# A change to a kernel

A Trainium2 kernel in raw Bass. Each change is traced through the code before it is run; then its result is given, and at the end why.

## The inputs

From the reference program:

~~~python
D_MODEL = 1024
BATCH = 1
SEQ = 512
DEPTH = 1
SSD_HEADDIM = 64
SSD_HEADS = 24
SSD_INNER = SSD_HEADS * SSD_HEADDIM
SSD_GROUPS = 4
SSD_STATE = 128
SSD_CONV = 5
SSD_CHUNK = 128
SSD_BC = 2 * SSD_GROUPS * SSD_STATE
XBC_DIM = SSD_INNER + SSD_BC
S5_GROUP = 16
S5_WIDTH = 768
S5_GROUPS = S5_WIDTH // S5_GROUP
S5_STATE = 64
N_BRANCHES = 2
IN_COLS = SSD_INNER + XBC_DIM + 2 * SSD_HEADS + S5_WIDTH + N_BRANCHES * D_MODEL
SPLITS = (SSD_INNER, SSD_INNER + XBC_DIM, SSD_INNER + XBC_DIM + 2 * SSD_HEADS,
          SSD_INNER + XBC_DIM + 2 * SSD_HEADS + S5_WIDTH)
N_EXPERTS = 16
EXPERT_FF = 2816
CAPACITY_FACTOR = 2
DEEPNORM_ALPHA = (2.0 * DEPTH) ** 0.25
DEEPNORM_BETA = (8.0 * DEPTH) ** -0.25
LN_EPS = 1e-5
RMS_EPS = 1e-5
F32 = jnp.float32
kernel_name = "hybrid_ssd_s5_ec_moe_deepnorm"
~~~

The reference program's inputs, by name, type and shape:

~~~text
x: float32 [1, 512, 1024]
w_in: float32 [1, 1024, 6960]
conv_w: float32 [1, 5, 2560]
conv_b: float32 [1, 2560]
ssd_a_log_f: float32 [1, 24]
ssd_a_log_b: float32 [1, 24]
ssd_dt_bias_f: float32 [1, 24]
ssd_dt_bias_b: float32 [1, 24]
ssd_d: float32 [1, 24]
ssd_norm_g: float32 [1, 1536]
w_out_ssd: float32 [1, 1536, 1024]
s5_a_re_f: float32 [1, 48, 64]
s5_a_im_f: float32 [1, 48, 64]
s5_log_step_f: float32 [1, 48]
s5_a_re_b: float32 [1, 48, 64]
s5_a_im_b: float32 [1, 48, 64]
s5_log_step_b: float32 [1, 48]
s5_b_re: float32 [1, 48, 64, 16]
s5_b_im: float32 [1, 48, 64, 16]
s5_c_re: float32 [1, 48, 16, 64]
s5_c_im: float32 [1, 48, 16, 64]
s5_d: float32 [1, 768]
w_glu_a: float32 [1, 768, 1024]
w_glu_b: float32 [1, 768, 1024]
w_o: float32 [1, 1024, 1024]
ln1_g: float32 [1, 1024]
ln1_b: float32 [1, 1024]
w_router: float32 [1, 1024, 16]
w_e1: float32 [1, 16, 1024, 2816]
w_e3: float32 [1, 16, 1024, 2816]
w_e2: float32 [1, 16, 2816, 1024]
ln2_g: float32 [1, 1024]
ln2_b: float32 [1, 1024]
~~~

## The kernel

This version passes the check below. Parts that the changes do not touch are left out, as marked.

~~~python
from contextlib import ExitStack
import numpy as np
import concourse.bass as bass
from concourse import mybir
F32 = mybir.dt.float32
ALU = mybir.AluOpType
ACT = mybir.ActivationFunctionType
AX = mybir.AxisListType
P = 128
D_MODEL, SEQ = 1024, 512
KT = D_MODEL // P
TT = SEQ // P
HEADS, HEADDIM, GROUPS = 24, 64, 4
HG = HEADS // GROUPS
GI = HG * HEADDIM
INNER = HEADS * HEADDIM
XBC = INNER + 2 * GROUPS * P
CONV = 5
S5_W, S5_K, S5_P = 768, 16, 64
S5_G = S5_W // S5_K
GP = S5_G // 2
T = 4
NC = SEQ // T
PARAMS = 24
QB = 4
NQ = GP // QB
FINE = 16
COL_Z, COL_XBC = 0, INNER
COL_DT = COL_XBC + XBC
COL_U = COL_DT + 2 * HEADS
COL_GA = COL_U + S5_W
COL_GB = COL_GA + D_MODEL
EXPERTS, FF = 16, 2816
CAP = 2 * SEQ // EXPERTS
PAIRS = EXPERTS // 2
BANKS = [(512 * i, min(512, FF - 512 * i)) for i in range(6)]
ROW_BLOCKS = KT // 2
BLOCKS = len(BANKS)
LANDINGS = 12
U_SLICES = (0, 1, 4, 6)
ALPHA = 2.0 ** 0.25
EPS = 1e-5
TWO_PI = 2 * np.pi
PI_1 = 6.28125
PI_2 = float(np.float32(np.floor((TWO_PI - PI_1) * 2 ** 22) / 2 ** 22))
PI_3 = float(np.float32(TWO_PI - PI_1 - PI_2))
ROUND = 12582912.0
PI_LIM = 3.1415925
class Space:
    def __init__(self, arena, at, end):
        self.arena, self.at, self.end = arena, at, end
    def take(self, *shape, parts=P):
        n = int(np.prod(shape))
        v = self.arena[0:parts, self.at:self.at + n]
        self.at += n
        assert self.at <= self.end, (self.at, self.end)
        if len(shape) > 1:
            names = "abcdef"[:len(shape)]
            v = v.rearrange(f"p ({' '.join(names)}) -> p {' '.join(names)}", **dict(zip(names, shape)))
        return v
class Steps:
    def __init__(self, eng, sem):
        self.eng, self.sem, self.n = eng, sem, 0
    def done(self, ins):
        ins.then_inc(self.sem, 1)
        self.n += 1
        return ins
    def wait(self):
        self.eng.wait_ge(self.sem, self.n)
    def link(self, ins):
        self.done(ins)
        self.wait()
# ... lines 73 to 90 left out
def expert_groups():
    return [g for p in range(PAIRS) for g in [(w, p, j) for w in range(2) for j in range(ROW_BLOCKS)] + [(2, p, j) for j in range(BLOCKS)]]
def ring_places(sizes, start, end, aside):
    at, places, behind = start, [], []
    for u, n in enumerate(sizes):
# ... lines 96 to 105 left out
def encoder(nc, A, out):
    SL = weight_slices()
    GROUPS_E = expert_groups()
    group_at = {g: i for i, g in enumerate(GROUPS_E)}
    unit_size = [2 * FF if g[0] < 2 else BANKS[g[2]][1] // P * D_MODEL for g in GROUPS_E for e in range(2)]
# ... lines 111 to 124 left out
    with ExitStack() as ctx:
        WORDS = 57040
        arena = ctx.enter_context(nc.sbuf_tensor("arena", [P, WORDS], F32))
        ps = ctx.enter_context(nc.psum_tensor("ps", [P, 8, 512], F32))
        def sem(name):
            return ctx.enter_context(nc.semaphore(name))
        C = Space(arena, 0, 2440)
        ident, eps_col = C.take(P), C.take(1)
# ... lines 133 to 154 left out
        S = Space(arena, R.at, s5_end)
        x_nat = S.take(TT, D_MODEL)
# ... lines 157 to 188 left out
        S = Space(arena, R.at, top)
        xs = S.take(TT, INNER)
        bn = S.take(TT, GROUPS * P)
        bT, cT = S.take(GROUPS, SEQ), S.take(GROUPS, SEQ)
        zg_odd, zg_even = S.take(TT, GI), S.take(TT, GI)
        zg = (zg_even, zg_odd)
        ty5 = Space(arena, S.at - TT * GI, top).take(S5_W // P, SEQ)
        st = S.take(2, 2, TT - 1, GI)
        xw = S.take(2, GI)
        ty = S.take(5, GI)
        rms = S.take(2, 4)
        S2 = Space(arena, S.at, top)
        xraw = S2.take(4, SEQ + CONV - 1)
        cacc = S2.take(4, SEQ)
        xc = S2.take(4, SEQ)
        S = Space(arena, S.at, top)
        dmat, emat, gmat = S.take(2, HG, P), S.take(HG, P), S.take(2, HG, P)
        S = Space(arena, S2.at - 4 * SEQ, top)
        rhs_f, rhs_b = S.take(HG, P), S.take(HG, P)
        bc_prod = S.take(SEQ)
        S = Space(arena, late_at, top)
        small_at = S.at
        mix = S.take(TT, D_MODEL)
        mixT = S.take(2, KT, P)
        mix_end = S.at
        aside_at = S.at
        x_res = S.take(TT, D_MODEL)
# ... lines 216 to 221 stand in the diff
        sg_u = S.take(TT, 512)
        tmix = S.take(512)
        m_bank = ((0, 2, 3, 4), (1, 5, 6, 7))
        def x_bank(c, j):
            return 0 if c == TT - 1 and j else 1
        o_bank = ((3, 4), (6, 7))
        acc = x_res
        ASIDE = 7
        unit_place, unit_behind = ring_places(unit_size, ring_at, WORDS, {ASIDE: aside_at})
        S = Space(arena, small_at, mix_end)
        slot_no = S.take(CAP)
        aff, slotv = S.take(TT, EXPERTS), S.take(TT, EXPERTS)
        S3 = Space(arena, S.at, small_at + D_MODEL)
        logit, ex_t = S3.take(TT, EXPERTS), S3.take(TT, EXPERTS)
        sm = S3.take(3, TT)
        top64 = S3.take(2, CAP, parts=EXPERTS)
        threshold = S3.take(1, parts=EXPERTS)
        work = S3.take(2 * P, parts=EXPERTS)
        ones_l, m_le_l = S3.take(P), S3.take(P)
        over = Space(arena, S3.at, mix_end).take(TT, 2, EXPERTS)
        hid = S.take(FF)
        sel, selg = S.take(TT, 2, CAP), S.take(TT, 2, CAP)
        selgT = S.take(TT, P)
        xin = S.take(KT, P)
        ye = hT.rearrange("p a b -> p (a b)")
        names = """b_loaded params_loaded broadcasts_loaded consts_ready xT_ps xT_copied vec_ps u_ps u_copied u_stored u_loaded
        dt_ps dt_abs dt_exp dt_ln da_ready seg_ps seg_exp ls_filled step_exp lr_ready tanh_done theta_ready
        sin_done v_ready w_ready rot_angle rot_sin rot_ready gate_ps gate_copied g_stored sg_loaded bd_ready
        toep_ps toep_built toep_stored toep_loaded wT_ps wT_copied F_ps F_read par_ready conv_tap sel_built
        tab_ready X_ready y5_ps y5_copied y5_stored yT5_loaded ysT_ready slice_used dve_step act_step
        pool_step m_cleared maps_cleared xbc_ps xbc_raw conv_done silu_done nat_ps nat_copied z_ps z_silu
        xw_ready st_ps carried cb_ps segm_ps segm_exp mats_ready dmat_ready bc_ready g_ready yd_ps y_read gate_ready rms_sqrt
        yn_ready yt_ps yt_copied mix_ps mix_sig mix_read glu_done mix_ready mixT_ps mixT_copied wo_ps wo_read
# ... lines 255 to 261 stand in the diff
        slice_loaded = [sem(f"slice_loaded_{i}") for i in range(NW)]
        unit_loaded = [sem(f"unit_loaded_{i}") for i in range(LANDINGS)]
        s = type("Sems", (), sems)
        w_rows = {n: w_dram[n] for n in w_dram}
        group_released, n_used = {}, 0
        for g in GROUPS_E:
            which, p, j = g
            if which < 2 and j == ROW_BLOCKS - 1:
                group_released[g] = (s.up_ps, 6 * (2 * p + which + 1))
            elif which == 2 and j == BLOCKS - 1:
                group_released[g] = (s.y_ps, 2 * (p + 1))
            else:
                n_used += 1
                group_released[g] = (s.group_used, n_used)
        block = ctx.enter_context(nc.Block())
        @block.sync
        def _(sp):
            for c in range(TT):
                sp.dma_start(x_nat[:, c], A["x"][0][P * c:P * c + P]).then_inc(x_loaded[c], 16)
            def released(i):
                if i < FIRST_GATE:
                    return (s.u_ps, U_SLICES[i + 1]) if i < 3 else (s.dt_ps, 1)
                if i < FIRST_XBC:
                    return s.gate_ps, TT * (i - FIRST_GATE + 1)
                if i < FIRST_Z:
                    return s.xbc_ps, 4 * (i - FIRST_XBC + 1)
# ... lines 288 to 293 left out
            def slices(i0, i1):
                for i in range(i0, i1):
                    name, k0, nk, c0, w = SL[i]
                    if i >= NW:
                        sp.wait_ge(*released(i - NW))
                    src = w_rows[name].rearrange("(k p) n -> p k n", p=P)[:, k0:k0 + nk, c0:c0 + w]
                    sp.dma_start(wring[:, i % NW, 0:nk, 0:w], src).then_inc(slice_loaded[i % NW], 16)
            def toeplitz_blocks(q):
                sp.wait_ge(s.toep_built, q + 1)
                sp.dma_start(toep_dram.rearrange("(g j) w -> j g w", j=2 * S5_K)[:, QB * q:QB * q + QB, :],
                             toep.rearrange("p g i k -> p g (i k)")).then_inc(s.toep_stored, 16)
                sp.wait_ge(s.toep_stored, 16 * (q + 1))
                for b in range(2):
                    for t in range(T):
# ... lines 308 to 310 left out
                        sp.dma_start(M[r0:r0 + S5_K, QB * q:QB * q + QB, b * T * S5_K:(b + 1) * T * S5_K], src).then_inc(s.toep_loaded, 16)
            def y_to_dram(q):
                sp.wait_ge(s.y5_copied, q + 1)
                for b in range(2):
                    for t in range(T):
                        r0 = b * T * S5_K + t * S5_K
                        dst = y_dram.rearrange("(g b k) t c -> b t k g c", b=2, k=S5_K)[b, t, :, QB * q:QB * q + QB, :]
                        sp.dma_start(dst, y5[r0:r0 + S5_K].rearrange("p (g c) -> p g c", g=QB)).then_inc(s.y5_stored, 16)
            slices(0, FIRST_GATE + 1)
            sp.dma_start(w_r[:, 0], A["w_router"][0].rearrange("(k p) e -> p k e", p=P)).then_inc(s.wr_loaded, 16)
            sp.wait_ge(s.u_stored, 16 * (S5_W // P))
            for b in range(2):
                for t in range(T):
                    r0 = b * T * S5_K + t * S5_K
                    sp.dma_start(U[r0:r0 + S5_K], u_dram.rearrange("(g b j) s c -> b s j g c", b=2, j=S5_K)[b, t]).then_inc(s.u_loaded, 16)
            slices(FIRST_GATE + 1, FIRST_GATE + 2)
            sp.wait_ge(s.m_cleared, 1)
# ... lines 328 to 337 left out
            sp.wait_ge(s.gate_ready, (GROUPS - 1) * TT)
            sp.wait_ge(s.y5_stored, 16 * 2 * T * NQ)
            sp.dma_start(ty5, y_dram.rearrange("(n p) t c -> p n (t c)", p=P)).then_inc(s.yT5_loaded, 16)
            slices(FIRST_MIX + 1, FIRST_MIX + 2)
            sp.wait_ge(s.yt_copied, 3 * GROUPS * TT)
            sp.wait_ge(s.g_stored, 16 * GATES)
            for half in range(2):
                for j in range(2):
                    sp.dma_start(sg[:, half, j], g_dram[2 * half + j]).then_inc(s.sg_loaded, 16)
            slices(FIRST_MIX + 2, len(SL))
            sp.wait_ge(s.mix_ps, 1)
            sp.dma_start(x_res, A["x"][0].rearrange("(t p) d -> p t d", p=P)).then_inc(s.xres_loaded, 16)
            for i, name in enumerate(("ln1_g", "ln1_b")):
                sp.dma_start(lnrow[:, i, :], A[name][0].partition_broadcast(P)).then_inc(s.ln_loaded, 16)
            w_e = [A["w_e1"][0], A["w_e3"][0], A["w_e2"][0]]
            sp.wait_ge(s.mix_ready, 2 * TT)
            for u, n_ in enumerate(unit_size):
                which, p, j = GROUPS_E[u // 2]
                w = w_e[which][2 * p + u % 2]
                rows = (256 * j, 2) if which < 2 else (BANKS[j][0], BANKS[j][1] // P)
                src = w[rows[0]:rows[0] + P * rows[1]].rearrange("(p k) d -> p (k d)", k=rows[1])
                if u == ASIDE:
                    sp.wait_ge(s.h_ready, TT)
                elif unit_place[u] + n_ > W0 - router_words and unit_behind[u] is None:
                    sp.wait_ge(s.wo_ps, 2 * TT)
                    sp.wait_ge(s.max_ready, TT)
                freed = [v for v in (unit_behind[u], u - LANDINGS) if v is not None and v >= 0]
                if freed:
                    sp.wait_ge(*group_released[GROUPS_E[max(freed) // 2]])
                sp.dma_start(arena[:, unit_place[u]:unit_place[u] + n_], src).then_inc(unit_loaded[u % LANDINGS], 16)
            for c in range(TT):
                sp.wait_ge(*((s.ln2_ready, c + 1) if c < TT - 1 else (s.ln2_last, 1)))
                sp.dma_start(out[0][P * c:P * c + P], acc[:, c, :]).then_inc(s.out_stored, 16)
            sp.wait_ge(s.out_stored, 16 * TT)
        def state_maps(eng, n, tmp, q):
            if q >= 1:
                eng.wait_ge(s.bd_ready, q)
            gs = slice(QB * q, QB * q + QB)
            tmp = [x.rearrange("p (g i k) -> p g i k", g=QB, k=S5_K) for x in tmp]
            for d in range(2):
                powers = pt[:, 1, :, 0, gs, 1:] if d == 0 else pt[:, 0, :, 1, gs, 0:T]
                b_re, b_im = (mid2(bbar[:, d, r, gs, :], T) for r in range(2))
                p_re, p_im = (last(powers[:, r], S5_K) for r in range(2))
                o = [wc[:, :, d, r, :].rearrange("p g (i k) -> p g i k", k=S5_K) for r in range(2)]
                for t, (x, y) in enumerate(((p_re, b_re), (p_im, b_im), (p_re, b_im), (p_im, b_re))):
                    n.done(eng.tensor_tensor(tmp[t], x, y, ALU.mult))
                n.wait()
                n.done(eng.tensor_tensor(o[0], tmp[0], tmp[1], ALU.subtract))
                ins = eng.tensor_tensor(o[1], tmp[2], tmp[3], ALU.add)
                if d == 0:
                    n.link(ins)
                else:
                    ins.then_inc(s.w_ready, 1)
                    eng.wait_ge(s.w_ready, q + 1)
                    n.wait()
        @block.gpsimd
        def _(pool):
            n = Steps(pool, s.pool_step)
            n.link(pool.memset(ones, 1.0))
            pool.memset(eps_col, EPS).then_inc(s.consts_ready, 1)
            for m, step, op in ((ident, 1, ALU.is_equal), (m_le, 1, ALU.is_ge), (m_gt, -1, ALU.is_gt), (m_ge, -1, ALU.is_ge), (m_lt, 1, ALU.is_gt)):
# ... lines 399 to 407 left out
            def rotated(out, x, y, ready=None):
# ... lines 409 to 417 left out
                n.wait()
                n.done(pool.tensor_tensor(out[0], out[0], t[0], ALU.subtract))
                ins = pool.tensor_tensor(out[1], out[1], t[1], ALU.add)
                if ready is None:
                    n.link(ins)
                else:
                    ins.then_inc(ready, 1)
                    n.wait()
# ... lines 426 to 447 left out
            powers(fine, 0)
            powers(coarse, FINE.bit_length() - 1)
            for q in range(NQ):
                for d in range(2):
                    tables(q, d)
                    pool.wait_ge(s.tab_ready, 2 * q + d + 1)
                if q + 1 < NQ:
                    maps_tmp = pool_tmp.rearrange("p a b -> p (a b)").rearrange("p (i c) -> p i c", i=4)
                    state_maps(pool, n, [maps_tmp[:, i, :] for i in range(4)], q + 1)
            pool.wait_ge(s.nat_ps, 12)
            for i in range(GROUPS * TT):
                g, c = divmod(i, TT)
                f, b = slice(HG * g, HG * g + HG), slice(HEADS + HG * g, HEADS + HG * g + HG)
                if c == 0:
                    pool.wait_ge(s.silu_done, 17 + g)
                    if g >= 1:
                        pool.wait_ge(s.cb_ps, i)
                    pool.tensor_tensor(bc_prod, bT[:, g, :], cT[:, g, :], ALU.mult).then_inc(s.bc_ready, 1)
                if i >= 1:
                    pool.wait_ge(s.segm_ps, i)
                pool.tensor_tensor(rhs_f, first(m_le, HG), last(da[:, c, f], P), ALU.mult)
                pool.tensor_tensor(rhs_b, first(m_ge, HG), last(da[:, c, b], P), ALU.mult).then_inc(s.mats_ready, 1)
            pool.wait_ge(s.mixT_ps, 2)
            n.link(pool.memset(ones_l, 1.0))
            pool.affine_select(out=m_le_l, in_=ones_l, pattern=[[1, P]], compare_op=ALU.is_ge, fill=0.0, base=0,
                               channel_multiplier=-1).then_inc(s.late_consts, 1)
            pool.iota(slot_no, pattern=[[1, CAP]], base=1, channel_multiplier=0,
                      allow_small_or_imprecise_dtypes=True).then_inc(s.late_consts, 1)
            pool.wait_ge(s.ln_loaded, 64)
            for c in range(TT - 1):
                pool.wait_ge(s.ln2_scaled, c + 1)
                pool.tensor_tensor(acc[:, c, :], acc[:, c, :], lnrow[:, 1, :], ALU.add).then_inc(s.ln2_ready, 1)
        @block.scalar
        def _(act):
            n = Steps(act, s.act_step)
            def f(out, in_, func, **kw):
                return act.activation(out, in_, func, **kw)
            for d, side in enumerate("fb"):
                act.dma_start(par_raw[:, 3 * d, :], A["s5_a_re_" + side][0].rearrange("(g b) p -> g (b p)", b=2)).then_inc(s.params_loaded, 16)
                act.dma_start(par_raw[:, 3 * d + 1, :], A["s5_a_im_" + side][0].rearrange("(g b) p -> g (b p)", b=2)).then_inc(s.params_loaded, 16)
                act.dma_start(ls_raw[:, d, :], A["s5_log_step_" + side][0].rearrange("(g b) -> g b", b=2)).then_inc(s.params_loaded, 16)
            for r, name in enumerate(("s5_c_re", "s5_c_im")):
                for q in range(GP // 8):
                    for b in range(2):
                        act.dma_start(c_nat[:, q, r, b * S5_P:(b + 1) * S5_P],
                                       A[name][0].rearrange("(g b) k p -> b g k p", b=2)[b, 8 * q:8 * q + 8]).then_inc(s.params_loaded, 16)
            act.dma_start(vec_a[0:100], A["conv_w"][0].rearrange("k (t p) -> (k t) p", p=P)).then_inc(s.params_loaded, 16)
            act.dma_start(vec_a[100:120], A["conv_b"][0].rearrange("(t p) -> t p", p=P)).then_inc(s.params_loaded, 16)
            r0 = 0
            for name, rows in (("ssd_norm_g", INNER // P), ("ln1_g", KT), ("ln1_b", KT)):
                act.dma_start(vec_b[r0:r0 + rows], A[name][0].rearrange("(t p) -> t p", p=P)).then_inc(s.params_loaded, 16)
                r0 += rows
            act.dma_start(vec_d, A["s5_d"][0].rearrange("(g j) -> g j", j=2 * S5_K)).then_inc(s.params_loaded, 16)
            for d, side in enumerate("fb"):
                c = slice(d * HEADS, (d + 1) * HEADS)
                act.dma_start(dt_bias[:, c], A["ssd_dt_bias_" + side][0].partition_broadcast(P)).then_inc(s.broadcasts_loaded, 16)
                act.dma_start(a_neg[:, c], A["ssd_a_log_" + side][0].partition_broadcast(P)).then_inc(s.broadcasts_loaded, 16)
            act.dma_start(d_row, A["ssd_d"][0].partition_broadcast(P)).then_inc(s.broadcasts_loaded, 16)
            for r, name in enumerate(("s5_b_re", "s5_b_im")):
                act.dma_start(b_raw[:, r], A[name][0].rearrange("(g b) p k -> (b p) g k", b=2)).then_inc(s.b_loaded, 16)
# ... lines 508 to 510 left out
            f(small[:, 3], small[:, 1], ACT.Tanh, scale=0.5).then_inc(s.tanh_done, 1)
            act.wait_ge(s.theta_ready, 1)
            f(small[:, 5], small[:, 4], ACT.Sin)
            f(small[:, 6], small[:, 4], ACT.Sin, scale=0.5).then_inc(s.sin_done, 1)
            for c in range(S5_W // P):
                act.wait_ge(s.u_ps, c + 1)
                f(uT[:, c, :].rearrange("p (s c) -> p c s", s=T), ps[:, c % 2, :].rearrange("p (c s) -> p c s", s=T),
                  ACT.Copy).then_inc(s.u_copied, 1)
                act.wait_ge(s.u_copied, c + 1)
                act.dma_start(u_dram[P * c:P * (c + 1)], uT[:, c, :].rearrange("p (s c) -> p s c", s=T)).then_inc(s.u_stored, 16)
                if c == 3:
                    act.wait_ge(s.rot_angle, 1)
                    f(rot_flat[1], ang, ACT.Sin)
                    f(ang_half, ang, ACT.Sin, scale=0.5).then_inc(s.rot_sin, 1)
            act.wait_ge(s.dt_abs, 1)
            f(w_end[:, :, :], w_end[:, :, :], ACT.Exp, scale=-1.0).then_inc(s.dt_exp, 1)
            act.wait_ge(s.dt_exp, 1)
            f(w_end[:, :, :], w_end[:, :, :], ACT.Ln, bias=ones[:, 0:1]).then_inc(s.dt_ln, 1)
            act.wait_ge(s.broadcasts_loaded, 80)
            f(a_neg, a_neg, ACT.Exp).then_inc(s.dt_ln, 1)
            def block_diagonal(q):
# ... lines 532 to 539 left out
                for b in range(2):
                    p, c = slice(64 * b, 64 * b + 64), slice(64 * b, 64 * b + 64)
                    for d in range(2):
                        i0 = S5_K if d == 0 else 0
                        f(vbd[p, q % 2, :, d, :, c], vc[p, q % 2, :, d, :, i0:i0 + 64], ACT.Copy)
                        f(wbd[p, :, d, :, c], wc[p, :, d, :, :], ACT.Copy)
                        r = f(bpad[p, :, d, :, S5_K * b:S5_K * b + S5_K],
                              bbar[p, d, :, QB * q:QB * q + QB, :].rearrange("p r g k -> p g r k"), ACT.Copy)
# ... lines 548 to 560 left out
            n.done(f(logit_rows.rearrange("p r e -> p (r e)"), ps[:, 7, 0:2 * EXPERTS], ACT.Copy))
# ... lines 562 to 574 left out
            for q in range(NQ):
                for j in range(QB):
# ... lines 577 to 580 left out
                    f(wT[:, i % 2].rearrange("p a b -> p (a b)"), ps[:, 5 + i % 2, :], ACT.Copy).then_inc(s.wT_copied, 1)
# ... lines 582 to 588 left out
            for b in range(XBC // 512 + 1):
                for j in range(4):
                    i = 4 * b + j
                    if i < 20:
# ... lines 593 to 595 left out
                        f(xraw[:, j, 2:2 + SEQ], ps[:, i % 2, :], ACT.Copy).then_inc(s.xbc_raw, 1)
                for j in range(4):
                    i = 4 * (b - 1) + j
                    if 0 <= i < 16:
# ... lines 600 to 602 left out
                        f(dst, src, ACT.Copy).then_inc(s.nat_copied, 1)
# ... lines 604 to 624 left out
            def dt_matrix(i):
# ... lines 626 to 628 left out
                for j in range(HG):
                    h0 = HG * g + j
                    r = f(dmat[:, i % 2, j, :], m_gt, ACT.Identity, scale=dt_step[:, c, h0:h0 + 1], bias=dtime[:, c, h0:h0 + 1])
                r.then_inc(s.dmat_ready, 1)
            def root(i):
                act.wait_ge(s.gate_ready, i + 1)
                n.link(f(ty[:, 0], ty[:, 3], ACT.Square, accum_out=rms[:, i % 2, 0:1]))
                f(rms[:, i % 2, 1:2], rms[:, i % 2, 0:1], ACT.Sqrt, scale=1.0 / GI, bias=eps_col).then_inc(s.rms_sqrt, 1)
            def y_copied(i):
                g, c = divmod(i, TT)
                act.wait_ge(s.yt_ps, i + 1)
                for j in range(3):
                    f(yT[:, 3 * g + j, P * c:P * c + P], ps[:, 1, P * j:P * (j + 1)], ACT.Copy,
                      scale=norm_g[:, 3 * g + j:3 * g + j + 1]).then_inc(s.yt_copied, 1)
# ... lines 643 to 651 left out
            for i in range(GROUPS * TT):
# ... lines 653 to 662 left out
                elif c == TT - 2:
                    act.wait_ge(s.yT5_loaded, 16)
                    for k in range(S5_W // P):
                        f(ysT[:, k, :].rearrange("p (c s) -> p c s", s=T), ty5[:, k, :].rearrange("p (s c) -> p c s", s=T),
                          ACT.Copy).then_inc(s.ysT_ready, 1)
# ... lines 668 to 676 left out
            def mix_transposed(c):
                for j in range(2):
# ... lines 679 to 681 left out
                    f(mixT[:, c % 2, 4 * j:4 * j + 4, :].rearrange("p a b -> p (a b)"), ps[:, 2 * j, :], ACT.Copy).then_inc(s.mixT_copied, 1)
            def deviation(c):
                act.wait_ge(s.var_ready, c + 1)
                f(mv[:, c, 2:3], mv[:, c, 1:2], ACT.Sqrt, bias=eps_col).then_inc(s.std_ready, 1)
            def x_transposed(c):
                for j in range(2):
# ... lines 688 to 690 left out
                    f(hT[:, 4 * j:4 * j + 4, :].rearrange("p a b -> p (a b)"), ps[:, x_bank(c, j), :], ACT.Copy).then_inc(s.hT_copied, 1)
            def exponents(c):
                act.wait_ge(s.max_ready, c + 1)
                f(ex_t[:, c, :], logit[:, c, :], ACT.Exp, scale=-1.0, bias=sm[:, 0, c:c + 1], accum_out=sm[:, 1, c:c + 1]).then_inc(s.rexp_done, 1)
# ... lines 695 to 705 left out
            def token_columns(p):
                for j in range(2):
                    act.wait_ge(s.xin_ps, 2 * p + j + 1)
                    f(xin[:, 4 * j:4 * j + 4, :].rearrange("p a b -> p (a b)"), ps[:, j, :], ACT.Copy).then_inc(s.xin_copied, 1)
            def first_token_columns():
                act.wait_ge(s.xin_ps, 1)
                f(xin[:, 0:2, :].rearrange("p a b -> p (a b)"), ps[:, 6, 0:2 * P], ACT.Copy).then_inc(s.xin_copied, 1)
                act.wait_ge(s.xin_ps, 2)
                n.link(f(xin[:, 2:6, :].rearrange("p a b -> p (a b)"), ps[:, 7, :], ACT.Copy))
                f(xin[:, 6:8, :].rearrange("p a b -> p (a b)"), ps[:, 6, 0:2 * P], ACT.Copy).then_inc(s.xin_copied, 1)
            def gated(p):
                for i, (c0, w) in enumerate(BANKS):
                    act.wait_ge(s.up_ps, 12 * p + i + 1)
                    f(hid[:, c0:c0 + w], ps[:, i, 0:w], ACT.Silu).then_inc(s.silu_half, 1)
            def hidden_columns(p, banks):
                for i in banks:
                    c0, w = BANKS[i]
                    act.wait_ge(s.hidT_ps, 6 * p + i + 1)
                    f(hid[:, c0:c0 + w], ps[:, i, 0:w], ACT.Copy).then_inc(s.hidT_copied, 1)
            def expert_rows(p):
                for j in range(2 if p + 1 < PAIRS else 1):
                    act.wait_ge(s.y_ps, 2 * p + j + 1)
                    if p >= 1:
                        act.wait_ge(s.sc_ps, 2 * TT * p)
                    f(ye[:, 512 * j:512 * j + 512], ps[:, 6 + j, :], ACT.Copy).then_inc(s.ye_copied, 1)
            first_token_columns()
            for p in range(PAIRS):
                gated(p)
                hidden_columns(p, range(6))
                if p == 0:
                    act.wait_ge(s.up_ps, 12)
                    for i, name in enumerate(("ln2_g", "ln2_b")):
                        act.dma_start(lnrow[:, i, :], A[name][0].partition_broadcast(P)).then_inc(s.ln_loaded, 16)
                act.wait_ge(s.selT_ps, p + 1)
                f(selgT.rearrange("p a b -> p (a b)"), ps[:, 2, :], ACT.Copy).then_inc(s.selT_copied, 1)
# ... lines 741 to 753 stand in the diff
                return pe.matmul(out, lhsT, rhs, start=a, stop=z)
            used = [0]
            def slice_wait():
                i = used[0]
                pe.wait_ge(slice_loaded[i % NW], 16 * (i // NW + 1))
                used[0] += 1
                return wring[:, i % NW]
            def before(m, c):
                sigmoids, products = (0, 3), (1, 2, 4, 5)
                if m in sigmoids:
                    return s.mix_sig, sigmoids.index(m) * TT + c + 1
                return s.mix_read, products.index(m) * TT + c + 1
            pe.wait_ge(s.consts_ready, 7)
            for i in range(2 * TT):
                c, j = divmod(i, 2)
                pe.wait_ge(x_loaded[c], 16)
                if i >= 2:
                    pe.wait_ge(s.xT_copied, i - 1)
                for k in range(4):
                    r = pe.transpose(ps[:, i % 2, P * k:P * k + P], x_nat[:, c, P * (4 * j + k):P * (4 * j + k + 1)], ident)
                r.then_inc(s.xT_ps, 1)
            def parameters_transposed():
                pe.wait_ge(s.params_loaded, 16 * PARAMS)
                pe.wait_ge(s.ls_filled, 1)
                for r in range(2):
# ... lines 779 to 818 left out
            for i, (m, c0) in enumerate(((m_le, 0), (m_ge, H), (m_gt, 0), (m_lt, H))):
# ... lines 820 to 1107 left out
            def gather(p):
                pe.wait_ge(s.sel_built, p + 1)
                for j in range(2):
                    pe.wait_ge(s.hidT_copied, 6 * (p - 1) + j + 1)
# ... lines 1112 to 1114 left out
            def up(p, which):
                for j in range(ROW_BLOCKS):
# ... lines 1117 to 1120 left out
                    for k in (2 * j, 2 * j + 1):
                        for i, (c0, n_) in enumerate(BANKS):
                            if k == 0 and which:
                                pe.wait_ge(s.silu_half, 6 * p + i + 1)
# ... lines 1125 to 1127 left out
                            if k == KT - 1:
                                r.then_inc(s.up_ps, 1)
                    if j < ROW_BLOCKS - 1:
                        r.then_inc(s.group_used, 1)
                    if j == 1 and which == 0 and p:
                        scatter(p - 1)
            def turn(p):
                for i, (c0, w) in enumerate(BANKS):
                    pe.wait_ge(s.hid_ready, 6 * p + i + 1)
                    block = hid[:, c0:c0 + w].rearrange("q (p k) -> q k p", k=w // P)
                    for t in range(w // P):
                        r = pe.transpose(ps[:, i, P * t:P * t + P], block[:, t, :], ident)
                    r.then_inc(s.hidT_ps, 1)
            def down(p, blocks):
                for j in blocks:
                    pe.wait_ge(s.hidT_copied, 6 * p + j + 1)
                    w = weights((2, p, j))
                    c0, last_t = BANKS[j][0], BANKS[j][1] // P - 1
                    for t in range(last_t + 1):
                        for n_ in range(2):
                            for e in range(2):
                                r = mm(ps[64 * e:64 * e + 64, 6 + n_, :], hid[:, c0 + P * t + 64 * e:c0 + P * t + 64 * e + 64],
                                       w[e][:, 1024 * t + 512 * n_:1024 * t + 512 * n_ + 512], j == 0 and t == 0, j == BLOCKS - 1 and t == last_t)
                            if j == BLOCKS - 1 and t == last_t:
                                r.then_inc(s.y_ps, 1)
                    if j < BLOCKS - 1:
                        r.then_inc(s.group_used, 1)
            def scatter(p):
                for k in range(2 * TT):
                    c, j = divmod(k, 2)
                    if k < 2:
                        pe.wait_ge(s.ye_copied, 2 * p + 2)
                    else:
                        pe.wait_ge(s.acc_added, 2 * TT * p + k - 1)
                    mm(ps[:, 6 + k % 2, :], selgT[:, c, :], ye[:, 512 * j:512 * j + 512], True, True).then_inc(s.sc_ps, 1)
            def gates_transposed(p):
                pe.wait_ge(s.sel_ready, p + 1)
                pe.wait_ge(s.hidT_copied, 6 * p + 3)
                for k in range(TT):
                    r = pe.transpose(ps[:, 2, P * k:P * k + P], selg[:, k].rearrange("p a b -> p (a b)"), ident)
                r.then_inc(s.selT_ps, 1)
            def sums_so_far(c):
                for j in range(2):
                    mm(ps[:, 2 * c + j, :], ident, acc[:, c, 512 * j:512 * j + 512], True, False)
            first_gather(range(3))
            for p in range(PAIRS):
                pe.wait_ge(s.xin_copied, 2 * p + 2 if p else 1)
                if p:
                    pe.wait_ge(s.selT_copied, p)
# ... lines 1177 to 1179 left out
                if p:
                    pe.wait_ge(s.acc_added, 2 * TT * p)
                down(p, range(3))
                gates_transposed(p)
                if p + 1 < PAIRS:
                    gather(p + 1)
                else:
                    pe.wait_ge(s.hidT_copied, 6 * PAIRS)
                    pe.wait_ge(s.selT_copied, PAIRS)
# ... lines 1189 to 1191 left out
            pe.wait_ge(s.ye_copied, 2 * PAIRS)
            for c in range(TT):
                if c == TT - 1:
                    sums_so_far(c)
                for j in range(2):
                    mm(ps[:, 2 * c + j, :], selgT[:, c, :], ye[:, 512 * j:512 * j + 512], False, True).then_inc(s.sc_ps, 1)
        @block.vector
        def _(dve):
            n = Steps(dve, s.dve_step)
            tt, ts, stt = dve.tensor_tensor, dve.tensor_scalar, dve.scalar_tensor_tensor
            def reduce_phase(out, x, k, tmp, ready=None):
                n.link(ts(k, x, 1.0 / TWO_PI, ROUND, ALU.mult, ALU.add))
                n.link(ts(k, k, -ROUND, None, ALU.add))
                n.link(stt(tmp, k, -PI_1, x, ALU.mult, ALU.add))
                n.link(stt(out, k, -PI_2, tmp, ALU.mult, ALU.add))
                n.link(stt(tmp, k, -PI_3, out, ALU.mult, ALU.add))
# ... lines 1208 to 1213 left out
            def cmul(o_re, o_im, a_re, a_im, b_re, b_im, t):
# ... lines 1215 to 1218 left out
                tt(o_re, t[0], t[1], ALU.subtract)
                n.link(tt(o_im, t[2], t[3], ALU.add))
            def maps(q):
# ... lines 1222 to 1228 left out
                for d in range(2):
# ... lines 1230 to 1233 left out
                    for t, (x, y) in enumerate(((p_re, c_re), (p_im, c_im), (p_re, c_im), (p_im, c_re))):
                        n.done(tt(tv[t], x, y, ALU.mult))
                    n.wait()
                    n.done(tt(out[:, :, d, 0, :].rearrange("p g (i k) -> p g i k", k=S5_K), tv[0], tv[1], ALU.subtract))
                    ins = stt(out[:, :, d, 1, :], tv[2].rearrange("p g i k -> p g (i k)"), -1.0,
                               tv[3].rearrange("p g i k -> p g (i k)"), ALU.mult, ALU.subtract)
                    if d == 0:
                        n.link(ins)
                    else:
                        ins.then_inc(s.v_ready, 1)
                        n.wait()
# ... lines 1245 to 1262 left out
            n.done(tt(eye2, ident[0:32, 0:16], ident[0:32, 16:32], ALU.add))
            dve.tensor_copy(par.rearrange("p a b c -> p (a b c)"), ps[:, 4, 0:6 * GP]).then_inc(s.par_ready, 1)
            dve.wait_ge(s.par_ready, 1)
            n.wait()
# ... lines 1267 to 1274 left out
            n.link(ts(v(10), v(3), -1.0, 1.0, ALU.mult, ALU.add))
            n.link(dve.reciprocal(v(11), v(10)))
            n.link(stt(v(12), v(3), 2.0, v(11), ALU.mult, ALU.mult))
            n.link(ts(v(13), v(12), 1.0, None, ALU.add))
            dve.wait_ge(s.sin_done, 1)
            n.link(stt(v(14), v(6), 2.0, v(6), ALU.mult, ALU.mult))
            n.link(ts(v(15), v(14), -1.0, 1.0, ALU.mult, ALU.add))
            n.link(tt(v(16), v(12), v(15), ALU.mult))
            n.done(tt(v(17), v(16), v(14), ALU.subtract))
# ... lines 1284 to 1287 left out
            n.link(tt(v(22), v(20), v(21), ALU.add))
            n.done(dve.reciprocal(v(23), v(22)))
            n.done(ts(v(24), a_im, -1.0, None, ALU.mult))
            n.wait()
# ... lines 1292 to 1294 left out
            n.wait()
# ... lines 1296 to 1310 left out
            n.wait()
# ... lines 1312 to 1326 left out
            n.wait()
# ... lines 1328 to 1331 left out
            n.link(stt(rot_flat[0], ang_half, -2.0, ang_half, ALU.mult, ALU.mult))
            ts(rot_flat[0], rot_flat[0], 1.0, None, ALU.add).then_inc(s.rot_ready, 1)
# ... lines 1334 to 1336 left out
            n.link(tt(dtime, ps[:, 5, 0:TT * 2 * HEADS].rearrange("p (c h) -> p c h", c=TT), first(dt_bias, TT), ALU.add))
            stt(w_end, dtime, -1.0, dtime, ALU.mult, ALU.max).then_inc(s.dt_abs, 1)
            dve.wait_ge(s.dt_ln, 2)
            n.link(stt(dtime, dtime, 0.0, w_end, ALU.max, ALU.add))
            dve.scalar_tensor_tensor(da, dtime, -1.0, first(a_neg, TT), ALU.mult, ALU.mult).then_inc(s.da_ready, 1)
            def toeplitz_rows(q):
# ... lines 1343 to 1349 left out
                n.link(tt(o[:, :, T - 1, :], k[:, 1, :, T - 1, :], d_diag[:, QB * q:QB * q + QB, :], ALU.add))
                tt(o[:, :, T - 1, :], o[:, :, T - 1, :], k[:, 0, :, 0, :], ALU.add).then_inc(s.toep_built, 1)
            def recur(q, d):
# ... lines 1353 to 1365 left out
                tt(zr, zr, t1, ALU.add)
                tt(zi, zi, t2, ALU.subtract).then_inc(s.F_read, 1)
                dve.wait_ge(s.F_read, 2 * q + d + 1)
                for g in range(QB):
                    decay = modulus[:, d, QB * q + g:QB * q + g + 1].to_broadcast([P, NC])
                    n.done(dve.tensor_tensor_scan(sr[:, g], decay, zr[:, g], 0.0, ALU.mult, ALU.add))
                    n.done(dve.tensor_tensor_scan(si[:, g], decay, zi[:, g], 0.0, ALU.mult, ALU.add))
                n.wait()
# ... lines 1374 to 1378 left out
                for r, (x, y, op) in enumerate(((zr, t1, ALU.subtract), (zi, t2, ALU.add))):
# ... lines 1380 to 1384 left out
            for q in range(NQ):
                if q + 1 < NQ:
                    maps(q + 1)
                if q == 0:
                    dve.wait_ge(s.seg_exp, 1)
                    n.done(tt(w_end, w_end, dtime, ALU.mult))
                    n.done(tt(dt_step, dtime[:, :, HEADS:], dtime[:, :, 0:HEADS], ALU.subtract))
# ... lines 1392 to 1398 left out
            for b in range(XBC // 512):
                n.wait()
                for j in range(4):
                    i = 4 * b + j
                    for k in range(CONV):
                        if k == 0:
# ... lines 1405 to 1407 left out
                            r = ts(cacc[:, j], xraw[:, j, 0:SEQ], conv_w[:, i, 0:1], conv_b[:, i:i + 1], ALU.mult, ALU.add)
                        else:
                            dve.wait_ge(s.conv_tap, (CONV - 1) * i + k)
                            r = stt(cacc[:, j], xraw[:, j, k:k + SEQ], conv_w[:, i, k:k + 1], cacc[:, j], ALU.mult, ALU.add)
                        r.then_inc(s.conv_tap if k < CONV - 1 else s.conv_done, 1)
            n.wait()
# ... lines 1414 to 1424 left out
            def carry(g, j):
                for d, c in ((0, j), (1, TT - 1 - j)):
# ... lines 1427 to 1429 left out
                    if j:
# ... lines 1431 to 1434 left out
                        tt(to, to, ps[:, 6 + d, 0:GI], ALU.add).then_inc(s.carried, 1)
# ... lines 1436 to 1438 left out
            def mixing_matrix(i):
# ... lines 1440 to 1445 left out
                n.done(stt(diag_x[:, i % 2], dtime[:, c, HEADS + HG * g:HEADS + HG * g + HG], ps[:, 4, P:P + 1],
                           d_row[:, HG * g:HG * g + HG], ALU.mult, ALU.add))
# ... lines 1448 to 1463 left out
            for i in range(GROUPS * TT):
# ... lines 1465 to 1479 left out
                n.wait()
                for y in ([y1] if c >= 1 else []) + ([y2] if c < TT - 1 else []):
                    n.link(tt(y0, y0, y, ALU.add))
                tt(y0, y0, ps[:, 5, 0:GI], ALU.add).then_inc(s.y_read, 1)
# ... lines 1484 to 1492 left out
            for hf in range(2):
# ... lines 1494 to 1501 left out
                for c in range(TT):
# ... lines 1503 to 1509 left out
                    tt(o, o, tmix, ALU.add).then_inc(s.mix_ready, 1)
            def moments(x, c, ready):
                for j in range(2):
                    n.done(dve.bn_stats(stats[:, j, :], x[:, 512 * j:512 * j + 512]))
                n.wait()
                dve.bn_aggr(mv[:, c, 0:2], stats).then_inc(ready, 1)
            def centred(x, out, c):
                n.link(stt(out, x, mv[:, c, 0:1], lnrow[:, 0, :], ALU.subtract, ALU.mult))
            def normed(out, c):
                return stt(out, out, mv[:, c, 3:4], lnrow[:, 1, :], ALU.mult, ALU.add)
            def residual(c, j):
                dve.wait_ge(s.wo_ps, 2 * c + j + 1)
                stt(x_res[:, c, 512 * j:512 * j + 512], x_res[:, c, 512 * j:512 * j + 512], ALPHA,
                    ps[:, o_bank[c % 2][j], :], ALU.mult, ALU.add).then_inc(s.wo_read, 1)
            def logits(c):
                lg = logit[:, c, :]
                dve.wait_ge(s.logit_ps, c + 1)
                n.link(stt(lg, logit_rows[:, 0, :], mv[:, c, 0:1], ps[:, 5, EXPERTS * c:EXPERTS * c + EXPERTS], ALU.mult, ALU.subtract))
                n.link(stt(lg, lg, mv[:, c, 3:4], logit_rows[:, 1, :], ALU.mult, ALU.subtract))
# ... lines 1529 to 1542 left out
            def deviation_inverse(c):
                dve.wait_ge(s.std_ready, c + 1)
                n.link(dve.reciprocal(mv[:, c, 3:4], mv[:, c, 2:3]))
            dve.wait_ge(s.xres_loaded, 16)
            dve.wait_ge(s.ln_loaded, 32)
            n.wait()
# ... lines 1549 to 1578 left out
            n.link(tt(slotv, over[:, :, 0, :], over[:, :, 1, :], ALU.add))
            dve.wait_ge(s.late_consts, 2)
            def selection(p):
                numbers = slot_no.unsqueeze(1).unsqueeze(1).to_broadcast([P, TT, 2, CAP])
                if p >= 1:
                    dve.wait_ge(s.xin_ps, 2 * p)
                    dve.wait_ge(s.selT_ps, p)
                tt(sel, numbers, last(slotv[:, :, 2 * p:2 * p + 2], CAP), ALU.is_equal).then_inc(s.sel_built, 1)
                dve.wait_ge(s.sel_built, p + 1)
                tt(selg, sel, last(aff[:, :, 2 * p:2 * p + 2], CAP), ALU.mult).then_inc(s.sel_ready, 1)
            def hidden(p):
                for i, (c0, w) in enumerate(BANKS):
                    dve.wait_ge(s.silu_half, 6 * p + i + 1)
                    dve.wait_ge(s.up_ps, 12 * p + 6 + i + 1)
                    o = hid[:, c0:c0 + w]
                    tt(o, o, ps[:, i, 0:w], ALU.mult).then_inc(s.hid_ready, 1)
            def accumulate(p):
                for k in range(2 * TT):
                    c, j = divmod(k, 2)
                    o = acc[:, c, 512 * j:512 * j + 512]
                    dve.wait_ge(s.sc_ps, 2 * TT * p + k + 1)
                    if p:
                        r = tt(o, o, ps[:, 6 + k % 2, :], ALU.add)
                    else:
                        r = stt(o, h[:, c, 512 * j:512 * j + 512], ALPHA, ps[:, 6 + k % 2, :], ALU.mult, ALU.add)
                    r.then_inc(s.acc_added, 1)
            selection(0)
            for p in range(PAIRS):
                if p:
                    accumulate(p - 1)
                hidden(p)
                if p + 1 < PAIRS:
                    selection(p + 1)
            dve.wait_ge(s.y_ps, 2 * PAIRS)
            dve.wait_ge(s.sc_ps, 2 * TT * (PAIRS - 1))
# ... lines 1614 to 1628 stand in the diff
            dve.wait_ge(s.ln2_scale, TT)
            normed(acc[:, TT - 1, :], TT - 1).then_inc(s.ln2_last, 1)
NAMES = ["x", "w_in", "conv_w", "conv_b", "ssd_a_log_f", "ssd_a_log_b", "ssd_dt_bias_f", "ssd_dt_bias_b", "ssd_d",
         "ssd_norm_g", "w_out_ssd", "s5_a_re_f", "s5_a_im_f", "s5_log_step_f", "s5_a_re_b", "s5_a_im_b", "s5_log_step_b",
         "s5_b_re", "s5_b_im", "s5_c_re", "s5_c_im", "s5_d", "w_glu_a", "w_glu_b", "w_o", "ln1_g", "ln1_b", "w_router",
         "w_e1", "w_e3", "w_e2", "ln2_g", "ln2_b"]
def kernel(**inputs):
    import concourse.bacc as bacc
    from concourse.bass_utils import run_bass_kernel_spmd
    nc = bacc.Bacc("TRN2", target_bir_lowering=False, num_devices=1, dynamic_dma_scratch_size=1024)
    arrays = {f"in_{n}": np.ascontiguousarray(inputs[n]) for n in NAMES}
    aps = {n: nc.dram_tensor(f"in_{n}", arrays[f"in_{n}"].shape, F32, kind="ExternalInput").ap() for n in NAMES}
    out = nc.dram_tensor("out", (1, SEQ, D_MODEL), F32, kind="ExternalOutput").ap()
    encoder(nc, aps, out)
    return run_bass_kernel_spmd(nc, [arrays], core_ids=[0]).results[0]["out"]
~~~

## The check

Each version is built for the chip and then run in the instruction-level simulator with its race detector on. The run must end, and the outputs must be finite and agree with the reference within bounds. A version can fail by a data race, a semaphore race, a deadlock, NaN or inf, wrong values, a read of memory that it has not written, or a refusal by the build. The simulator fills memory that was never written with NaN and refuses most reads of bytes that still belong to an earlier tile. The race detector takes semaphore waits and drains, with what follows from them, as order. Queue order serves between TensorE's matmuls and transposes, except in the row-tile case below; on another engine it does not order a compute instruction's write after an earlier compute instruction's read, whatever the distance. It also counts as data races, when nothing orders them, two engines on one PSUM bank and 32-partition quadrant, reads included; two matmuls from different row tiles of one tiling mode into one bank and quadrant; and two Pool instructions in which different Q7 cores both read or both write the same 16 partitions, the cores being counted from each operand's start partition. A wait on an engine's compute instruction covers its earlier compute instructions. Most reads of SBUF or PSUM bytes last written under another tensor's name are refused, padding included.

## Change 1, to the kernel above

~~~diff
--- before.py
+++ after.py
@@ -216,6 +216,7 @@
         lnrow = S.take(2, D_MODEL)
         h = S.take(TT, D_MODEL)
         stats, mv = S.take(2, 6), S.take(TT, 4)
+        row_sums = S.take(TT, 3)
         hT = S.take(KT, P)
         ring_at = S.at
         sg = S.take(2, 2, TT, 512)
@@ -255,7 +256,7 @@
         var_ready std_ready h_ready xres_loaded ln_loaded hT_ps hT_copied wr_loaded logit_ps max_ready
         rexp_done aff_ready affT_ps late_consts threshold_ready threshold_ps over_ready slot_ps wr_scaled rows_ps
         sel_ready xin_ps xin_copied
-        selT_ps selT_copied up_ps silu_half hid_ready hidT_ps hidT_copied y_ps ye_copied sc_ps acc_added group_used ln2_var
+        selT_ps selT_copied up_ps silu_half hid_ready hidT_ps hidT_copied y_ps ye_copied sc_ps acc_added group_used ln2_var ln2_mean
         ln2_std ln2_rows ln2_scale ln2_scaled ln2_ready ln2_last out_stored""".split()
         sems = {n: sem(n) for n in names}
         x_loaded = [sem(f"x_loaded_{i}") for i in range(TT)]
@@ -741,13 +742,28 @@
                 if p + 1 < PAIRS:
                     token_columns(p + 1)
                 expert_rows(p)
-            for c in range(TT):
-                act.wait_ge(s.ln2_var, c + 1)
+            def last_deviation(c):
+                act.wait_ge(s.ln2_var, c // 2 + 1)
                 f(mv[:, c, 2:3], mv[:, c, 1:2], ACT.Sqrt, bias=eps_col).then_inc(s.ln2_std, 1)
-                if c < TT - 1:
-                    act.wait_ge(s.ln2_rows, 2 * c + 2)
-                    act.wait_ge(s.ln2_scale, c + 1)
-                    f(acc[:, c, :], acc[:, c, :], ACT.Copy, scale=mv[:, c, 3:4]).then_inc(s.ln2_scaled, 1)
+            def last_moments(c):
+                act.wait_ge(s.sc_ps, 2 * TT * (PAIRS - 1) + 2 * c + 2)
+                x = ps[:, 2 * c:2 * c + 2, :].rearrange("p a b -> p (a b)")
+                n.link(f(hid[:, 0:D_MODEL], x, ACT.Identity, accum_out=row_sums[:, c, 0:1]))
+                f(row_sums[:, c, 1:2], row_sums[:, c, 0:1], ACT.Copy, scale=-1.0 / D_MODEL).then_inc(s.ln2_mean, 1)
+                act.wait_ge(s.ln2_mean, c // 2 + 1)
+                n.link(f(hid[:, D_MODEL:2 * D_MODEL], x, ACT.Square, bias=row_sums[:, c, 1:2], accum_out=row_sums[:, c, 2:3]))
+                f(mv[:, c, 2:3], row_sums[:, c, 2:3], ACT.Sqrt, scale=1.0 / D_MODEL, bias=eps_col).then_inc(s.ln2_std, 1)
+            def last_scaled(c):
+                act.wait_ge(s.ln2_rows, 2 * c + 2)
+                act.wait_ge(s.ln2_scale, c + 1)
+                f(acc[:, c, :], acc[:, c, :], ACT.Copy, scale=mv[:, c, 3:4]).then_inc(s.ln2_scaled, 1)
+            last_deviation(0)
+            last_moments(1)
+            last_scaled(0)
+            last_deviation(2)
+            last_moments(3)
+            last_scaled(1)
+            last_scaled(2)
         @block.tensor
         def _(pe):
             def mm(out, lhsT, rhs, a, z):
@@ -1614,15 +1630,19 @@
             dve.tensor_copy(ye[:, 512:1024], ps[:, 7, :]).then_inc(s.ye_copied, 1)
             dve.wait_ge(s.ln_loaded, 64)
             for c in range(TT):
-                for j in range(2):
-                    dve.wait_ge(s.sc_ps, 2 * TT * (PAIRS - 1) + 2 * c + j + 1)
-                    n.done(dve.bn_stats(stats[:, j, :], ps[:, 2 * c + j, :]))
-                n.wait()
-                dve.bn_aggr(mv[:, c, 0:2], stats).then_inc(s.ln2_var, 1)
-                dve.wait_ge(s.ln2_var, c + 1)
+                if c % 2 == 0:
+                    for j in range(2):
+                        dve.wait_ge(s.sc_ps, 2 * TT * (PAIRS - 1) + 2 * c + j + 1)
+                        n.done(dve.bn_stats(stats[:, j, :], ps[:, 2 * c + j, :]))
+                    n.wait()
+                    dve.bn_aggr(mv[:, c, 0:2], stats).then_inc(s.ln2_var, 1)
+                    dve.wait_ge(s.ln2_var, c // 2 + 1)
+                else:
+                    dve.wait_ge(s.ln2_mean, c // 2 + 1)
                 for j in range(2):
                     o = slice(512 * j, 512 * j + 512)
-                    stt(acc[:, c, o], ps[:, 2 * c + j, :], mv[:, c, 0:1], lnrow[:, 0, o], ALU.subtract, ALU.mult).then_inc(s.ln2_rows, 1)
+                    mean, op = (mv[:, c, 0:1], ALU.subtract) if c % 2 == 0 else (row_sums[:, c, 1:2], ALU.add)
+                    stt(acc[:, c, o], ps[:, 2 * c + j, :], mean, lnrow[:, 0, o], op, ALU.mult).then_inc(s.ln2_rows, 1)
                 dve.wait_ge(s.ln2_std, c + 1)
                 dve.reciprocal(mv[:, c, 3:4], mv[:, c, 2:3]).then_inc(s.ln2_scale, 1)
             dve.wait_ge(s.ln2_rows, 2 * TT)
~~~

### Trace

1. The hunks in order.
 - Arena: `row_sums = S.take(TT, 3)` adds 12 words before `hT`, so `hT`, `ring_at` and `sg` move up 48 bytes per partition.
 - Semaphores: `ln2_mean` is added.
 - ScalarE tail: the one loop over c becomes `last_deviation` (c = 0, 2), `last_moments` (c = 1, 3) and `last_scaled` (0, 1, 2). `last_moments` reads PSUM banks 2c and 2c+1, and writes `hid[:, 0:2048]`, `row_sums` and `mv[:, c, 2:3]`.
 - VectorE tail: `bn_stats`/`bn_aggr` stay only for even c. Odd c waits on `ln2_mean` and uses `row_sums[:, c, 1:2]` with `ALU.add`.

2. Space and names. The 12 words are 48 bytes. The body of `ring_places` is left out, so the exact end of the ring cannot be formed; the growth is small. `row_sums` column 0 is written by the `Identity` accumulator, column 1 by the `Copy`, column 2 by the `Square` accumulator, each before its reader on ScalarE. No byte of it is read earlier under that name in the printed lines.

3. Semaphore values with TT = 4 and PAIRS = 8. The base is 2*4*7 = 56.
 - `ln2_var` now counts c = 0 and c = 2 only. VectorE waits for c//2+1, which is 1 then 2, and ScalarE waits for the same values.
 - `ln2_mean` counts c = 1 and c = 3: values 1 and 2, waited for as c//2+1 = 1 and 2.
 - `ln2_std` is raised by ScalarE in the order c = 0, 1, 2, 3, which matches VectorE's `c + 1`.
 - `ln2_scale` is raised by VectorE in c order; `last_scaled(c)` waits for c+1.
 Each counter has one incrementing engine, so no wait is met by a different engine's increment.

4. Can the new order lock up? ScalarE: deviation 0 needs `ln2_var` 1, which VectorE gives from `sc_ps` 57 and 58. Moments 1 needs `sc_ps` 56+4 = 60, from TensorE alone. VectorE at c = 1 needs `ln2_mean` 1, then `ln2_std` 2; both come from moments 1, which needs nothing from VectorE's c = 1. Scaled 0 needs `ln2_rows` 2 and `ln2_scale` 1, from c = 0. Deviation 2 needs `ln2_var` 2, which VectorE reaches after finishing c = 1. Moments 3 needs `sc_ps` 64. Scaled 1 and 2 need VectorE's c = 1 and 2. There is no cycle, and Pool's `ln2_scaled` of 1, 2, 3 still arrives in order.

5. Does writing `hid` destroy something still read? The last readers of `hid` are the `down(7, …)` matmuls. The final scatter matmuls are issued on TensorE after those, and `sc_ps` 60 comes from one of them; a wait on an engine's compute instruction covers its earlier compute instructions. The earlier VectorE products into `hid` were consumed through `hid_ready` and the turns. Within ScalarE, `n.link` on `Identity` and on `Square` puts a completion wait before the next round reuses the same columns. That access is ordered.

6. Are the operands legal? `x` is `ps[:, 2c:2c+2, :]` flattened, 1024 fp32 across two adjacent banks; ScalarE's PSUM free limit is 4K and the Trainium skill says one instruction may read several banks. `accum_out` with `Square` already stands in `root`. The `stt` has a single PSUM tensor, with its `[P, 1]` scalar in SBUF. Arithmetic: column 1 is −sum/1024, so `add` centres correctly, and `Square` with that bias gives the sum of squared deviations, scaled by 1/1024 under the root. The values would be right.

7. Are writers and readers of one bank kept apart? At c = 1, ScalarE's `Identity` reads banks 2 and 3 after `sc_ps` 60, which is TensorE's last write there; TensorE goes on to banks 4 to 7. VectorE at c = 0 reads banks 0 and 1. So the `Identity` pass meets no one: VectorE reaches banks 2 and 3 only after `ln2_mean` 1, which the `Copy` raises after `n.link` has seen the `Identity` finish.

8. What about the second pass? The ScalarE lines are:
 `f(row_sums[:, c, 1:2], …).then_inc(s.ln2_mean, 1)`, `act.wait_ge(s.ln2_mean, c // 2 + 1)`, then `f(hid[:, D_MODEL:2 * D_MODEL], x, ACT.Square, …)`, reading banks 2 and 3 for c = 1.
 The VectorE lines are:
 `dve.wait_ge(s.ln2_mean, c // 2 + 1)`, then `stt(acc[:, c, o], ps[:, 2 * c + j, :], mean, …)`, reading bank 2 for j = 0 and bank 3 for j = 1.
 Both engines are released by the same increment, `ln2_mean` 1, and both then read banks 2 and 3 on all 128 partitions.

9. Does another wait order those reads? VectorE's next wait on ScalarE is `dve.wait_ge(s.ln2_std, c + 1)`, raised by the `Sqrt` after the `Square`, but it stands after the two `stt` instructions. From the other side, ScalarE's `Square` waits only for `ln2_mean`; its wait on `ln2_rows` comes later, in `last_scaled(1)`, where the value is 4. Neither read is before the other. The Trainium skill states that two different engines on one bank and 32-partition quadrant collide with a ScalarE read against a VectorE read included, and that the colliding reads return wrong data. The check counts this pair as a data race.

10. The same at c = 3: `ln2_mean` 2 releases both the `Square` on banks 6 and 7 and VectorE's `stt` on banks 6 and 7. For even c, ScalarE reads only `mv`, `acc` and `eps_col`, so c = 0 and c = 2 do not collide. In the old loop VectorE alone read these banks at this point, so the exposure is new.

11. Weighing. The semaphore counts, order of progress, operands and arithmetic hold on the printed lines. The unordered reads of banks 2 and 3 by ScalarE's `Square` and VectorE's `stt` exist on every schedule, and are met first at c = 1, before any output could differ. The unseen ring arithmetic is a small remaining risk of a build refusal. The forecast is a data race by PSUM bank conflict.

Verdict before the run: it fails with a data race (chance of passing: 4 in 100).

### Result

The version failed with a data race.

~~~text
PsumBankConflict: PSUM bank conflict (core 0): Activation READ(ps) and the earlier DVE READ(ps) both use PSUM bank 2, partitions 0-31, and nothing orders them: the earlier instruction is DVE instruction #1067 and engine Activation is only synchronized with DVE instructions through #1063.
Prior Instruction I-9797 : DVE TensorScalarPtr wait:S[ln2_mean]>=1 out=[dt.float32@arena_set+7297:[[57040, 128], [1, 512]]] in=[dt.float32@ps_set+1024:[[4096, 128], [1, 512]], dt.float32@arena_set+16545:[[57040, 128], [1, 1]], dt.float32@arena_set+10369:[[57040, 128], [1, 512]]] op0=AluOpType.add reverse0=False op1=AluOpType.mult reverse1=False apply_transpose=False is_tensor_scalar_addr=False is_scalar_tensor_tensor=True is_tensor_tensor_scan=False negate_second_output=False  update:S[ln2_rows]++1
Current Instruction I-2263 : ACT Activation wait:S[ln2_mean]>=1 out=[dt.float32@arena_set+1345:[[57040, 128], [1, 1024]], dt.float32@arena_set+16546:[[57040, 128], [1, 1]]] in=[dt.float32@ps_set+1024:[[4096, 128], [1, 1024]], dt.float32@arena_set+16545:[[57040, 128], [1, 1]], 1, 0] func=ActivationFunctionType.Square  update:S[act_step]++1
~~~

## Trying a fix

Steps 8 and 9 found it: I-9797, VectorE's `stt`, and I-2263, ScalarE's `Square`, both wait only for `ln2_mean` 1 and read bank 2. One repair is to leave one PSUM reader there; `Identity` already leaves the rows in `hid[:, 0:D_MODEL]`, so `Square` can read those, for c = 3 too.

~~~diff
--- before.py
+++ after.py
@@ -752,5 +752,5 @@
                 f(row_sums[:, c, 1:2], row_sums[:, c, 0:1], ACT.Copy, scale=-1.0 / D_MODEL).then_inc(s.ln2_mean, 1)
                 act.wait_ge(s.ln2_mean, c // 2 + 1)
-                n.link(f(hid[:, D_MODEL:2 * D_MODEL], x, ACT.Square, bias=row_sums[:, c, 1:2], accum_out=row_sums[:, c, 2:3]))
+                n.link(f(hid[:, D_MODEL:2 * D_MODEL], hid[:, 0:D_MODEL], ACT.Square, bias=row_sums[:, c, 1:2], accum_out=row_sums[:, c, 2:3]))
                 f(mv[:, c, 2:3], row_sums[:, c, 2:3], ACT.Sqrt, scale=1.0 / D_MODEL, bias=eps_col).then_inc(s.ln2_std, 1)
             def last_scaled(c):
~~~

ScalarE's only PSUM read left in `last_moments` is `Identity`, finished by `n.link` before `Copy` raises `ln2_mean`, so VectorE follows it. That link also orders the new read of `hid`, and the link on `Square` orders it before c = 3 rewrites those columns. Values, counts and space stay as they were. The risk left is a second fault in the later tail, which the stop at c = 1 hid; the printed waits show none. Chance of passing: 91 in 100.

The patched version passed the check.

The run confirms that `Square` reading `hid[:, 0:D_MODEL]` closes the conflict at c = 1 and at c = 3, which share the line, and that no later fault was hidden; the patched version was not run on a chip. It cures the fault without a new wait, so ScalarE's second pass may still overlap VectorE's rows, and no part of the change is given up. The printed tail shows no other place to mend.

## Why change 1 failed

The rule that decides the case is the check's, and the Trainium skill's page on PSUM states it as well: two engines may not use one PSUM bank and 32-partition quadrant unordered, reads included. Before the change VectorE alone made both passes over these banks, `bn_stats` and then `stt`, after TensorE's `sc_ps`; ScalarE's tail read no PSUM.

On a chip this is harmful when the reads overlap: the PSUM page measured ScalarE reads against VectorE reads on one bank and quadrant raising `PSUM_COLLISION`, with mostly wrong data read. This kernel was not run on a chip.

The trace in hindsight. The forecast before the first run was right. Steps 8 and 9 decided it and hold. Step 10's second conflict, c = 3 on banks 6 and 7, follows from the code but was not reached, since the failure came first; the patched version does not have it, as ScalarE's one read of those banks there ends before `ln2_mean` 2. The call that issues the last `down` matmuls is in lines left out, but printed waits bear step 5 out: the final scatters follow `ye_copied` 16, whose last increment follows VectorE's wait for `y_ps` 16, raised by the last of those matmuls. Step 2 leaves the ring's end open; the build went through, so space is settled.

To carry over. When a reduction over PSUM moves to a second engine in several passes, check that every pass that still reads PSUM is ordered before or after the other engine's use of the same bank and quadrant. A semaphore raised for an earlier result, such as the mean, orders only the passes that finished before it; a later pass must be ordered before or after the other engine's use, for example by waiting for the other engine or coming before the semaphore, or read a copy in SBUF as here.
